# A change to a kernel

A Trainium2 kernel in raw Bass. Each change is traced through the code before it is run; then its result is given, and at the end why.

## The inputs

From the reference program:

~~~python
D_MODEL = 1024
BATCH = 1
SEQ = 512
DEPTH = 1
GRID_W = 64
CTX_LEN = 256
NORM_EPS = 1e-6
N_MOD = 6
NA_HEADS = 16
NA_HEAD_DIM = 64
NA_WIDTH = NA_HEADS * NA_HEAD_DIM
NA_KH = 8
NA_KW = 16
ROPE_BASE = 10000.0
SSD_WIDTH = 2 * D_MODEL
SSD_HEAD_DIM = 64
SSD_HEADS = SSD_WIDTH // SSD_HEAD_DIM
SSD_GROUPS = 4
SSD_STATE = 128
SSD_CONV = 5
SSD_CHUNK = 128
SSD_XBC = SSD_WIDTH + 2 * SSD_GROUPS * SSD_STATE
N_EXPERTS = 16
EXPERT_FF = 2048
EC_CAPACITY_FACTOR = 2
IN_COLS = 3 * NA_WIDTH + SSD_WIDTH + SSD_XBC + 2 * SSD_HEADS + 2 * D_MODEL
RW_HEADS = 8
RW_HEAD_DIM = 64
RW_DIM = RW_HEADS * RW_HEAD_DIM
W_LORA = 64
A_LORA = 64
G_LORA = 128
GN_EPS = 64e-5
MLA_HEADS = 8
QK_NOPE = 64
QK_ROPE = 32
V_HEAD = 64
Q_LORA = 384
KV_LORA = 256
ROPE_THETA = 10000.0
Q_BLOCK = 128
N_GROUPS = 4
EXPERTS_PER_GROUP = 8
N_EXPERTS_2 = N_GROUPS * EXPERTS_PER_GROUP
TOP_K = 2
D_EXPERT = 256
EXPERT_BLOCK = 256
RW_COLS = 3 * RW_DIM + W_LORA + A_LORA + G_LORA
GATE_COLS = 2 * D_MODEL
def setup_inputs(seed=0):
    out = dict(first_inputs(seed))
    for name, value in second_inputs(seed + 1).items():
        if name != "x":
            out[name + "_2"] = value
    return out
def setup_inputs(seed=0):
    import zlib
    import numpy as np
    out = dict(_drawn_inputs(seed))
    spreads = {}
    factors = {'norm_post_ffn': 3.226,
     'na_rpb': 6.68,
     'rw_w_up_2': 30.433,
     'rw_k_k_2': 20.048,
     'rw_k_a_2': 12.867,
     'rw_gn_w_2': 20.608,
     'rw_gn_b_2': 23.609,
     'mla_g_qa_2': 4.077,
     'mla_g_kva_2': 4.847,
     'moe_b_group_2': 17.904,
     'moe_b_router_2': 19.22,
     'final_norm_g_2': 7.696,
     'ffn_norm_g_2': 5.316}
    for name, (base, spread) in spreads.items():
        noise = np.random.default_rng([zlib.crc32(name.encode()), seed]).standard_normal(out[name].shape)
        drawn = base * np.exp(spread * noise) if base else spread * noise
        out[name] = jnp.asarray(drawn.astype(out[name].dtype))
    for name, factor in factors.items():
        out[name] = (out[name] * factor).astype(out[name].dtype)
    return out
~~~

## The kernel

This version passes the check below. Parts that the changes do not touch are left out, as marked.

~~~python
from contextlib import ExitStack
import numpy as np
import concourse.bass as bass
from concourse import mybir
P = 128
D = 1024
KD = D // P
L = 512
LT = L // P
CTX = 256
CT_TILES = CTX // P
EPS = 1e-6
# ... lines 13 to 19 left out
HD = 64
GRID_W = 64
GRID_H = L // GRID_W
WIN_W = 16
N_DR = 2 * GRID_H - 1
N_DC = 2 * WIN_W - 1
# ... lines 26 to 37 left out
RPB_PAD = 64
# ... lines 39 to 42 left out
RW_D = 512
# ... lines 44 to 47 left out
MLA_QK = 96
MLA_NOPE = 64
# ... lines 50 to 82 left out
        first = (d % (HD // 2)) < half
# ... lines 84 to 121 left out
CONST_GROUPS = {"all": ("ident", "na_cos"), "na": ("na_cos", "rw_mid"), "rw": ("rw_mid", "mla_swap"), "mla": ("mla_swap", "idx4"),
                "moe": ("idx4", None)}
class Steps:
    def __init__(self, eng, sem, start=0):
        self.eng, self.sem, self.start, self.n = eng, sem, start, 0
# ... lines 127 to 130 left out
class Kernel:
    def __init__(self, nc, dram):
        self.nc, self.dram = nc, dram
        self.offsets, self.n_constants = constant_offsets()
        self.loaded = {}
# ... lines 136 to 138 left out
def load_constants(k, scope, group):
    first, last = CONST_GROUPS[group]
# ... lines 141 to 147 left out
def stage(k, label):
    ctx = ExitStack()
# ... lines 150 to 152 left out
        k.nc.all_engine_barrier(sem_only=True)
    ctx.callback(retire)
    def sb(name, shape, dt=F32):
        return ctx.enter_context(k.nc.sbuf_tensor(f"{label}_{name}", shape, dt))
    def ps(name, shape):
        return ctx.enter_context(k.nc.psum_tensor(f"{label}_{name}", shape, F32))
    def sem(name):
        sems.append(k.nc.alloc_semaphore(f"{label}_{name}"))
        return sems[-1]
    return ctx, sb, ps, sem
def load(k, label, moves):
    ctx, sb, ps, sem = stage(k, label)
    with ctx:
        moved = sem("moved")
        block = ctx.enter_context(k.nc.Block())
        @block.sync
        def _(sp):
# ... lines 170 to 178 stand in the diff
        if xn is None:
            xn = sb("xn", [P, nt, D])
        square = sb("square", [P, D])
        ss = sb("ss", [P, nt])
        rstd = sb("rstd", [P, nt])
        pt = ps("pt", [P, 4, 512])
# ... lines 185 to 190 stand in the diff
            for t in range(nt):
                link(act.activation(square[:, :], x[:, t, :], ACT.Square, accum_out=ss[:, t:t + 1]))
            act.activation(rstd[:, :], ss[:, :], ACT.Sqrt, scale=1.0 / D, bias=k.const("eps")).then_inc(root_ready, 1)
        @block.vector
        def _(dve):
            link = Steps(dve, dve_step)
            dve.wait_ge(root_ready, 1)
            link(dve.reciprocal(rstd[:, :], rstd[:, :]))
            for t in range(nt):
                dve.tensor_scalar(xn[:, t, :], x[:, t, :], rstd[:, t:t + 1], None, ALU.mult).then_inc(row_ready, 1)
# ... lines 201 to 217 left out
def transpose_rows(k, label, x, nt, nf, xT, scale=None):
    nc = k.nc
    ctx, sb, ps, sem = stage(k, label)
# ... lines 221 to 223 left out
        block = ctx.enter_context(nc.Block())
# ... lines 225 to 243 left out
class WeightsAhead:
    def __init__(self, k, scope, name):
# ... lines 246 to 249 left out
        for b in range(2):
            sems.append(k.nc.alloc_semaphore(f"{name}_loaded{b}"))
        self.loaded, self.count, self.pending = sems, 0, None
    def buffer(self, b, kt, width):
        return self.tile[:, b, 0:kt * width].rearrange("p (k n) -> p k n", n=width)
    def load_first(self, sp, b, w, kt, width):
        source = w.rearrange("(k p) n -> p k n", p=P)[:, :, b * width:(b + 1) * width]
        sp.dma_start(self.buffer(b, kt, width), source).then_inc(self.loaded[b], 16)
        self.pending = (kt, width)
    def start(self, w, kt, width):
        ctx, sb, ps, sem = stage(self.k, f"{self.name}_start")
        with ctx:
            block = ctx.enter_context(self.k.nc.Block())
            @block.sync
# ... lines 264 to 270 stand in the diff
        if ahead is None:
            tile = sb("wt", [P, 2, kt, width])
            wt = [tile[:, b] for b in range(2)]
            loaded, before, coming = [sem("loaded0"), sem("loaded1")], 0, None
        else:
            wt = [ahead.buffer(b, kt, width) for b in range(2)]
# ... lines 277 to 279 left out
        extra = [sb(n, s) for n, s in buffers]
        product_ready, product_taken = sem("product_ready"), sem("product_taken")
        out_step = sem("out_step")
        block = ctx.enter_context(nc.Block())
# ... lines 284 to 288 left out
        def _(sp):
# ... lines 290 to 292 left out
            if pairs > 1:
                with sp.Fori(1, pairs) as i:
                    for b in range(2):
                        sp.wait_ge(product_ready, (2 * i + (b - 1)) * per)
                        sp.dma_start(wt[b], w_view[:, :, bass.ds((2 * i + b) * width, width)]).then_inc(loaded[b], 16)
            if then is not None:
                for b in range(2):
                    sp.wait_ge(product_ready, (n_chunks - 1 + b) * per)
                    ahead.load_first(sp, b, *then)
        @block.tensor
        def _(pe):
            with pe.Fori(0, pairs) as i:
                for b in range(2):
                    pe.wait_ge(loaded[b], 16 * i + (before + 16))
                    for g, (stat, mov, rows, cols, _) in enumerate(groups(wt[b], 2 * i + b)):
                        bank = (b * per + g) % 4
                        pe.wait_ge(product_taken, (2 * i + b) * per + (g + 1))
                        for j in range(kt):
                            last = pe.matmul(acc[0:rows, bank, 0:cols], stat(j), mov(j), start=(j == 0), stop=(j == kt - 1))
# ... lines 312 to 317 stand in the diff
                    for g, (_, _, rows, cols, place) in enumerate(groups(wt[b], 2 * i + b)):
                        eng.wait_ge(product_ready, (2 * i + b) * per + (g + 1))
                        product = acc[0:rows, (b * per + g) % 4, 0:cols]
# ... lines 321 to 338 left out
    ctx, sb, ps, sem = stage(k, label)
    with ctx:
        rows = sb("rows", [P, len(sets), P])
        pt = ps("pt", [P, len(sets), 512])
        loaded, ready, taken = [sem(f"loaded{i}") for i in range(len(sets))], sem("ready"), sem("taken")
        block = ctx.enter_context(nc.Block())
        sizes = [sum(v.shape[0] for v in vectors) for vectors, cols in sets]
        @block.sync
        def _(sp):
            for i, (vectors, cols) in enumerate(sets):
                a = 0
                for v in vectors:
                    sp.dma_start(rows[a:a + v.shape[0], i, :], v).then_inc(loaded[i], 16)
                    a += v.shape[0]
        @block.tensor
        def _(pe):
            for i, (vectors, cols) in enumerate(sets):
                pe.wait_ge(loaded[i], 16 * len(vectors))
                pe.transpose(pt[:, i, 0:sizes[i]], rows[0:sizes[i], i, :], k.const("ident", sizes[i])[:, 0:sizes[i]]).then_inc(ready, 1)
        @block.vector
        def _(dve):
            for i, (vectors, cols) in enumerate(sets):
                dve.wait_ge(ready, i + 1)
                dve.tensor_copy(cols[:, 0:sizes[i]], pt[:, i, 0:sizes[i]]).then_inc(taken, 1)
            dve.wait_ge(taken, len(sets))
V_BADA, V_PREMIX, V_POSTMIX, V_PREFFN, V_POSTFFN, V_C, V_CCTX, V_CONVB = 0, 48, 56, 64, 72, 80, 88, 96
SH1, SC1, GA1, SH2, SC2, GA2 = (KD * i for i in range(6))
def modulations(k, vec, mod, scales, gains):
    nc = k.nc
    CHUNK = 4 * P
    pairs = 6 * D // CHUNK // 2
    ctx, sb, ps, sem = stage(k, "ada")
    with ctx:
        cs = sb("silu", [P, KD, 32])
        wt = sb("wt", [P, 2, KD, CHUNK])
        rows = sb("rows", [P, 2, P])
        acc, pt = ps("acc", [P, 2, 512]), ps("pt", [P, 2, 512])
        loaded = [sem("loaded0"), sem("loaded1")]
        cleared, silued, product_ready, rows_ready, flipped, taken = (sem(x) for x in ("cleared", "silued", "product_ready", "rows_ready", "flipped", "taken"))
        block = ctx.enter_context(nc.Block())
        w_view = k.dram["w_ada"][0].rearrange("(k p) n -> p k n", p=P)
        @block.sync
        def _(sp):
            with sp.Fori(0, pairs) as i:
                for b in range(2):
                    sp.wait_ge(product_ready, 2 * i + (b + 1))
                    sp.dma_start(wt[:, b], w_view[:, :, bass.ds((2 * i + b) * CHUNK, CHUNK)]).then_inc(loaded[b], 16)
        @block.scalar
        def _(act):
            act.wait_ge(cleared, 1)
            act.activation(cs[:, :, 0], vec[:, V_C:V_C + KD], ACT.Silu).then_inc(silued, 1)
            act.activation(cs[:, :, 1], vec[:, V_CCTX:V_CCTX + KD], ACT.Silu).then_inc(silued, 1)
# ... lines 391 to 418 left out
    ctx, sb, ps, sem = stage(k, "ada_b")
    with ctx:
        step = sem("step")
        block = ctx.enter_context(nc.Block())
# ... lines 423 to 432 left out
def spread_columns(k, label, cols, rows, moves=()):
    nc = k.nc
    ctx, sb, ps, sem = stage(k, label)
# ... lines 436 to 438 left out
        diag_ready, rows_ready, taken, moved = sem("diag_ready"), sem("rows_ready"), sem("taken"), sem("moved")
        block = ctx.enter_context(nc.Block())
        if moves:
            @block.sync
            def _(sp):
                for dst, src in moves:
                    sp.dma_start(dst, src).then_inc(moved, 16)
                sp.wait_ge(moved, 16 * len(moves))
        @block.vector
        def _(dve):
            dve.tensor_tensor(diag[:, :, :], k.const("ident").unsqueeze(1).to_broadcast([P, KD, P]),
                              cols.unsqueeze(2).to_broadcast([P, KD, P]), ALU.mult).then_inc(diag_ready, 1)
            dve.wait_ge(rows_ready, 1)
            dve.tensor_copy(rows, bank[:, :, :].rearrange("p b n -> p (b n)")).then_inc(taken, 1)
            dve.wait_ge(taken, 1)
        @block.tensor
        def _(pe):
            pe.wait_ge(diag_ready, 1)
            for h in range(2):
                last = pe.matmul(bank[:, h, :], k.const("ones"), diag[:, 4 * h:4 * h + 4, :].rearrange("p j n -> p (j n)"), start=True, stop=True)
            last.then_inc(rows_ready, 1)
def rotate(k, q, key):
    nc = k.nc
    ctx, sb, ps, sem = stage(k, "rope")
# ... lines 463 to 466 left out
        swapped, turned_ready, scaled, done = sem("swapped"), sem("turned_ready"), sem("scaled"), sem("done")
        block = ctx.enter_context(nc.Block())
        @block.tensor
        def _(pe):
            for n, (x, j) in enumerate(jobs):
                if n >= 4:
                    pe.wait_ge(turned_ready, n - 3)
                pe.matmul(bank[:, n % 4, :], k.const("na_swap"), x[:, j, :], start=True, stop=True).then_inc(swapped, 1)
        @block.gpsimd
        def _(pool):
            for n, (x, j) in enumerate(jobs):
                pool.wait_ge(swapped, n + 1)
                pool.tensor_tensor(x[:, j, :], x[:, j, :], k.const("na_cos"), ALU.mult).then_inc(scaled, 1)
        @block.vector
        def _(dve):
            def add(n):
                x, j = jobs[n]
                dve.wait_ge(turned_ready, n + 1)
                dve.wait_ge(scaled, n + 1)
                dve.tensor_tensor(x[:, j, :], x[:, j, :], turned[:, n % 2, :], ALU.add).then_inc(done, 1)
# ... lines 487 to 497 left out
    ctx, sb, ps, sem = stage(k, "na")
# ... lines 499 to 516 left out
        block = ctx.enter_context(nc.Block())
# ... lines 518 to 528 left out
        def _(pool):
            for i in range(TURNS):
                pool.wait_ge(bias_loaded[i], 16 * 2 * TURN)
                for h in range(TURN * i, TURN * (i + 1)):
                    b = bias[:, h, :].rearrange("p (m c) -> p m c", c=GRID_W)
                    pool.tensor_tensor(b, b, mask, ALU.add).then_inc(masked, 1)
# ... lines 535 to 622 left out
def conv_silu(k, label, hT, hcT, pads, tile0, n_tiles, vec, taps, xw, xcw, targets, ahead, then_tile=None):
# ... lines 624 to 651 left out
    ctx, sb, ps, sem = stage(k, label + "_t")
# ... lines 653 to 655 left out
        block = ctx.enter_context(nc.Block())
        jobs = []
        for tile, rows, rows_c, col in targets:
# ... lines 659 to 663 left out
        def _(act):
            for j in range(n_tiles):
                b = vec[:, V_CONVB + tile0 + j:V_CONVB + tile0 + j + 1]
                act.activation(xw[:, j, :], xw[:, j, :], ACT.Silu, bias=b).then_inc(silued, 1)
                act.activation(xcw[:, j, :], xcw[:, j, :], ACT.Silu, bias=b).then_inc(silued, 1)
            act.wait_ge(silued, 2 * n_tiles)
# ... lines 670 to 679 left out
        def _(dve):
            for n, (tile, src, nt, rows, col) in enumerate(jobs):
                dve.wait_ge(flipped, n + 1)
                dve.tensor_copy(rows[:, :, col:col + P],
                                bank[:, n % 4, 0:nt * P].rearrange("p (t c) -> p t c", c=P)).then_inc(taken, 1)
# ... lines 685 to 687 left out
    ctx, sb, ps, sem = stage(k, "dt")
# ... lines 689 to 695 left out
        loaded, ready, step, act_step = sem("loaded"), sem("ready"), sem("step"), sem("act_step")
        exp_in, exp_out, ln_in, a_ready, sums_ready, done = (sem(x) for x in ("exp_in", "exp_out", "ln_in", "a_ready", "sums_ready", "done"))
        block = ctx.enter_context(nc.Block())
        @block.sync
        def _(sp):
            sp.dma_start(w[:, :, :], k.dram["w_in"][0][:, COL_DT:COL_DT + 64].rearrange("(k p) n -> p k n", p=P)).then_inc(loaded, 16)
            for i, d in enumerate(("fwd", "bwd")):
                sp.dma_start(bias[:, 32 * i:32 * i + 32], k.dram["ssd_dt_bias_" + d][0:1, :].to_broadcast([P, 32])).then_inc(loaded, 16)
                sp.dma_start(a_log[:, 32 * i:32 * i + 32], k.dram["ssd_a_log_" + d][0:1, :].to_broadcast([P, 32])).then_inc(loaded, 16)
# ... lines 705 to 757 left out
    ctx, sb, ps, sem = stage(k, "ssd")
# ... lines 759 to 782 left out
        block = ctx.enter_context(nc.Block())
        def tile(u):
            return u[2] if u[0] else LT + u[2]
# ... lines 786 to 848 left out
        def _(act):
            for m in range(len(mains)):
                act.wait_ge(seg_ready, m + 1)
                if m >= 2:
                    act.wait_ge(diag_ready, m - 1)
                act.activation(lx[:, m % 2].rearrange("p (b h) l -> p b (h l)", b=2), seg[:, :, :], ACT.Exp).then_inc(exped, 1)
# ... lines 855 to 893 left out
def ssd_gate_norm(k, y, xs, z, skip):
    nc = k.nc
    ctx, sb, ps, sem = stage(k, "gatenorm")
    GW = SSD_W // SSD_G
    n = LT * SSD_G
    with ctx:
# ... lines 900 to 902 left out
        skipped_ready, gated, squared, step, act_step, normed = (sem(x) for x in ("skipped_ready", "gated", "squared", "step", "act_step", "normed"))
        block = ctx.enter_context(nc.Block())
# ... lines 905 to 932 left out
def gated_branch(k, label, w_gate, hT, w, feats, inT, uT, add, ahead, then=None):
    nc = k.nc
    with ExitStack() as outer:
# ... lines 936 to 940 left out
        width = min(512, KD * 512 // feats)
        project(k, label + "_g", w_gate, KD, 512, 2, gate_groups, sigmoid, engine="scalar", ahead=ahead, then=(w, feats, width))
        per = width // P
        def groups(wt, c):
            return [(lambda j, m=m: wt[:, j, m * P:(m + 1) * P], lambda j: inT[:, j, :], P, L, at(uT, per * c + m)) for m in range(per)]
        def merge(dve, link, product, place, c, g, extra):
            s = at(gate, per * c + g)
            if not add:
                return dve.tensor_tensor(place, product, s, ALU.mult)
# ... lines 950 to 968 stand in the diff
            for t in range(LT):
                link(act.activation(square[:, :], branch[:, t, :], ACT.Square, accum_out=ss[:, t:t + 1]))
            act.activation(rstd[:, :], ss[:, :], ACT.Sqrt, scale=1.0 / D, bias=k.const("eps")).then_inc(root_ready, 1)
        @block.vector
        def _(dve):
# ... lines 974 to 983 stand in the diff
    dump = dump or (lambda name, ap: None)
    def vectors(*names):
# ... lines 986 to 993 left out
    def tile(scope, name, shape):
        return scope.enter_context(nc.sbuf_tensor(name, shape, F32))
# ... lines 996 to 1000 left out
    with ExitStack() as outer:
        uT = tile(outer, "uT", [P, KD, L])
        with ExitStack() as mid:
            hT = tile(mid, "hT", [P, KD, L])
# ... lines 1005 to 1039 left out
            with ExitStack() as s:
# ... lines 1041 to 1070 left out
                with ExitStack() as s1:
# ... lines 1072 to 1074 left out
                    project(k, "p_z", w_z, KD, 512, 4,
                            lambda wt, c: [(lambda j, t=t: hT[:, j, t * P:(t + 1) * P], lambda j: wt[:, j, :], P, 512,
                                            z[:, t, bass.ds(c * 512, 512)]) for t in range(LT)],
# ... lines 1078 to 1093 stand in the diff
        done = sem("done")
        block = ctx.enter_context(k.nc.Block())
        @block.vector
        def _(dve):
            for t in tiles:
                dve.memset(t, 0.0).then_inc(done, 1)
            dve.wait_ge(done, len(tiles))
# ... lines 1101 to 1104 left out
class ExpertWeights:
    def __init__(self, k, scope, label, gate_up, down):
        sems = []
        scope.callback(lambda: (k.nc.clear_and_free_semaphores(sems), k.nc.all_engine_barrier(sem_only=True)))
        self.k, self.label, self.gate_up, self.down = k, label, gate_up, down
# ... lines 1110 to 1125 left out
        ctx, sb, ps, sem = stage(self.k, f"{self.label}_start")
# ... lines 1127 to 1129 left out
            def _(sp):
                for b in range(2):
                    self.load_gate_up(sp, b, 0, b)
                    self.load_down(sp, b, 0, b)
# ... lines 1134 to 1136 left out
    ctx, sb, ps, sem = stage(k, label)
# ... lines 1138 to 1155 left out
        block = ctx.enter_context(nc.Block())
# ... lines 1157 to 1317 left out
def choose_tokens(k, h2T, w, rank, aff):
    nc = k.nc
    ctx, sb, ps, sem = stage(k, "choose")
    E = EC_E
    with ctx:
# ... lines 1323 to 1326 left out
        scored, exp_in, exp_out, aff_ready, wide_ready, chosen_T, back, chosen_ready, counted, step = (
            sem(x) for x in ("scored", "exp_in", "exp_out", "aff_ready", "wide_ready", "chosen_T", "back", "chosen_ready", "counted", "step"))
        block = ctx.enter_context(nc.Block())
# ... lines 1330 to 1350 left out
        def _(act):
            act.wait_ge(exp_in, 1)
            act.activation(aff[:, :, :], aff[:, :, :], ACT.Exp).then_inc(exp_out, 1)
        @block.vector
        def _(dve):
# ... lines 1356 to 1372 left out
            dve.tensor_copy(chosen[:, :, :].rearrange("p t e -> p (t e)"), score[:, 0:LT * E]).then_inc(chosen_ready, 1)
            dve.wait_ge(counted, 1)
# ... lines 1375 to 1381 stand in the diff
    def tile(scope, name, shape):
# ... lines 1383 to 1389 stand in the diff
        def down(e, s):
            return expert_weights(k.dram["w_exp_down"], e)[s * EXPERT_SET:(s + 1) * EXPERT_SET, :]
        with ExitStack() as s:
# ... lines 1393 to 1399 stand in the diff
            with ExitStack() as s1:
                h2T = tile(s1, "ec_h2T", [P, KD, L])
                norm_transpose(k, "ec_norm", x, LT, h2T, sc, sh, xn=xn)
                choose_tokens(k, h2T, w_router, rank, aff)
                dump("ec_rank", rank)
            clear(k, "ec_clear", [out[:, :, :]])
            run_experts(k, "ec", EC_E, EC_FF, weights, xn, rank, aff, sc, sh, out)
# ... lines 1407 to 1414 stand in the diff
def rw_lora(k, hT, mu_cols, lw, a, g):
    nc = k.nc
    ctx, sb, ps, sem = stage(k, "lora")
    c0 = 3 * RW_D
    with ctx:
# ... lines 1420 to 1423 left out
        late = sb("late", [P, 2, L + 1])
# ... lines 1425 to 1428 left out
        loaded, ready, mixed, squashed, up_ready, up_taken, pre, done, step = (
            sem(x) for x in ("loaded", "ready", "mixed", "squashed", "up_ready", "up_taken", "pre", "done", "step"))
        block = ctx.enter_context(nc.Block())
# ... lines 1432 to 1455 left out
        def _(dve):
# ... lines 1457 to 1471 left out
            dve.wait_ge(done, 2)
            link(dve.tensor_scalar(lw[:, :, :], lw[:, :, :], -float(np.exp(-0.5)), None, ALU.mult))
        @block.scalar
        def _(act):
# ... lines 1476 to 1479 left out
            act.activation(lw[:, :, :], lw[:, :, :], ACT.Sigmoid).then_inc(done, 1)
            act.activation(a[:, :, :], a[:, :, :], ACT.Sigmoid).then_inc(done, 1)
def rw_shift(k, z):
    nc = k.nc
    n = 3 * RW_D
# ... lines 1485 to 1507 stand in the diff
    ctx, sb, ps, sem = stage(k, "scaled")
    S3 = [P, LT, RW_H, 64]
    with ctx:
# ... lines 1511 to 1517 left out
        loaded, cum_ready, cum_taken, ss_ready, root_ready, now_ready, before_ready, inv_ready, ends_ready, d_ready, step = (
            sem(x) for x in ("loaded", "cum_ready", "cum_taken", "ss_ready", "root_ready", "now_ready", "before_ready", "inv_ready", "ends_ready", "d_ready", "step"))
        block = ctx.enter_context(nc.Block())
# ... lines 1521 to 1526 left out
        def _(sp):
            for dst, name in ((k_k, "rw_k_k_2"), (k_a, "rw_k_a_2")):
                sp.dma_start(dst[:, :], k.dram[name][0:1, :].to_broadcast([P, RW_D])).then_inc(loaded, 16)
            sp.dma_start(r_k[:, :], k.dram["rw_r_k_2"].rearrange("a h d -> a (h d)").to_broadcast([P, RW_D])).then_inc(loaded, 16)
# ... lines 1531 to 1585 left out
    ctx, sb, ps, sem = stage(k, "rw_t")
# ... lines 1587 to 1589 left out
        block = ctx.enter_context(nc.Block())
# ... lines 1591 to 1600 left out
        def _(dve):
            for n, (p, t) in enumerate(jobs):
                if n % 2 == 0:
                    dve.wait_ge(flipped, n + 1)
                    dve.tensor_copy(T4[:, p, t].rearrange("p i n -> p (i n)"), bank[:, n % 4, :]).then_inc(taken[0], 1)
        @block.scalar
        def _(act):
            for n, (p, t) in enumerate(jobs):
                if n % 2:
                    act.wait_ge(flipped, n + 1)
                    act.activation(T4[:, p, t].rearrange("p i n -> p (i n)"), bank[:, n % 4, :], ACT.Copy).then_inc(taken[1], 1)
def rw_solve(k, z, Q, K, B, T4, GT, MT, N, y):
    nc = k.nc
    ctx, sb, ps, sem = stage(k, "solve")
# ... lines 1615 to 1625 left out
        block = ctx.enter_context(nc.Block())
# ... lines 1627 to 1774 left out
    ctx, sb, ps, sem = stage(k, "states")
    with ctx:
        S = sb("S", [P, RW_CH, RW_PAIRS, 64])
        nxt = ps("nxt", [P, 2, 512])
        out = ps("out", [P, 4, 512])
        moved, s_ready, y_ready, y_done, step = (sem(x) for x in ("moved", "s_ready", "y_ready", "y_done", "step"))
        block = ctx.enter_context(nc.Block())
# ... lines 1782 to 1830 left out
    ctx, sb, ps, sem = stage(k, "rw_fin")
# ... lines 1832 to 1835 left out
        loaded, var_ready, root_ready, bonus_ready, step = (sem(x) for x in ("loaded", "var_ready", "root_ready", "bonus_ready", "step"))
        block = ctx.enter_context(nc.Block())
# ... lines 1838 to 1844 left out
        def _(sp):
            sp.dma_start(gn_w[:, :], k.dram["rw_gn_w_2"][0:1, :].to_broadcast([P, RW_D])).then_inc(loaded, 16)
            sp.dma_start(gn_b[:, :], k.dram["rw_gn_b_2"][0:1, :].to_broadcast([P, RW_D])).then_inc(loaded, 16)
        @block.gpsimd
        def _(pool):
            for t in range(LT):
                v = z[:, t, 2 * RW_D:3 * RW_D]
                pool.tensor_tensor(heads(v), heads(v), spread(bonus, t), ALU.mult).then_inc(bonus_ready, 1)
        @block.scalar
        def _(act):
            act.wait_ge(var_ready, 1)
            act.activation(var[:, :, :], var[:, :, :], ACT.Sqrt, scale=1.0 / 64, bias=k.const("gn_eps")).then_inc(root_ready, 1)
# ... lines 1857 to 1875 left out
def mla_rows(k, down, qn, kvn, cT, sT, krT):
    nc = k.nc
    ctx, sb, ps, sem = stage(k, "mla_rows")
    H = MLA_ROPE // 2
# ... lines 1880 to 1892 left out
        loaded, reduced, sined, root_ready, table_ready, flipped, step, act_step = (
            sem(x) for x in ("loaded", "reduced", "sined", "root_ready", "table_ready", "flipped", "step", "act_step"))
        block = ctx.enter_context(nc.Block())
# ... lines 1896 to 1898 left out
        def _(sp):
            sp.dma_start(pos_i[:, :], k.dram["positions_2"].rearrange("a (t p) -> p (a t)", p=P),
                         allow_slow_non_contiguous=True).then_inc(loaded, 16)
# ... lines 1902 to 1956 left out
    ctx, sb, ps, sem = stage(k, "mla_up")
# ... lines 1958 to 1963 left out
        loaded, q_ready, raw_ready, swapped, turned_ready, q_done, k_ready, k_taken, kr_ready, v_ready, v_taken, pool_step = (
            sem(x) for x in ("loaded", "q_ready", "raw_ready", "swapped", "turned_ready", "q_done", "k_ready", "k_taken", "kr_ready", "v_ready", "v_taken", "pool_step"))
        block = ctx.enter_context(nc.Block())
        @block.sync
        def _(sp):
            sp.dma_start(wq[:, :, :], k.dram["mla_w_q_up_2"][0].rearrange("(k p) n -> p k n", p=P)).then_inc(loaded, 16)
            sp.dma_start(wkv[:, :, :], k.dram["mla_w_kv_up_2"][0].rearrange("(k p) n -> p k n", p=P)).then_inc(loaded, 16)
        @block.gpsimd
        def _(pool):
            for h in range(MLA_H):
                pool.tensor_copy(kT[MLA_NOPE:MLA_QK, h, :], krT[MLA_NOPE:MLA_QK, :]).then_inc(kr_ready, 1)
            pool.wait_ge(kr_ready, MLA_H)
# ... lines 1976 to 2032 left out
    ctx, sb, ps, sem = stage(k, "mla")
# ... lines 2034 to 2039 left out
        scored, masked, topped, exped, flipped, flip_taken, valued, normed, step = (
            sem(x) for x in ("scored", "masked", "topped", "exped", "flipped", "flip_taken", "valued", "normed", "step"))
        block = ctx.enter_context(nc.Block())
# ... lines 2043 to 2119 left out
def latent_attention(k, hT, o, w_down, ahead, then):
    nc = k.nc
    vec2 = k.second
    def tile(scope, name, shape):
        return scope.enter_context(nc.sbuf_tensor(name, shape, F32))
    with ExitStack() as s:
        load_constants(k, s, "mla")
        qT, kT, v = tile(s, "mla_qT", [MLA_QK, MLA_H, L]), tile(s, "mla_kT", [MLA_QK, MLA_H, L]), tile(s, "mla_v", [P, LT, MLA_H * 64])
        with ExitStack() as s1:
            cT, sT, krT = (tile(s1, n, [MLA_QK, L]) for n in ("mla_cT", "mla_sT", "mla_krT"))
            qnT, kvnT = tile(s1, "mla_qnT", [P, 3, L]), tile(s1, "mla_kvnT", [P, 2, L])
            with ExitStack() as s2:
# ... lines 2132 to 2134 left out
                project_rows(k, "p_mla", w_down, KD, hT, down, 2, n // 2, ahead=ahead, then=then)
                mla_rows(k, down, qn, kvn, cT, sT, krT)
                transpose_rows(k, "mla_qn_t", qn, LT, 3, qnT, vec2[:, W2_QA:W2_QA + 3])
# ... lines 2138 to 2144 stand in the diff
    w_in = k.dram["w_in_2"][0]
    def tile(scope, name, shape):
        return scope.enter_context(nc.sbuf_tensor(name, shape, F32))
# ... lines 2148 to 2154 left out
    with ExitStack() as outer:
        uT = tile(outer, "u2T", [P, KD, L])
        with ExitStack() as mid:
            hT, y = tile(mid, "h2mT", [P, KD, L]), tile(mid, "rw_y", [P, LT, RW_D])
            with ExitStack() as s:
                z = tile(s, "rw_z", [P, LT, 3 * RW_D])
# ... lines 2161 to 2169 stand in the diff
                with ExitStack() as s1:
                    Q, R, K_, B = (tile(s1, n, [P, LT, RW_D]) for n in ("rw_Q", "rw_R", "rw_K", "rw_B"))
                    D_next = tile(s1, "rw_D", [P, RW_PAIRS, RW_CH])
# ... lines 2173 to 2187 left out
            with ExitStack() as s:
                yT = tile(s, "rw_yT", [P, RW_D // P, L])
                transpose_rows(k, "rw_y_t", y, LT, RW_D // P, yT)
                gated_branch(k, "rw_br", w_gate_rw, hT, k.dram["w_branch_rw_2"][0], RW_D // P, yT, uT, add=False, ahead=ahead,
                             then=(w_down, KD, n_down // 2))
            with ExitStack() as s:
# ... lines 2194 to 2219 stand in the diff
    E, G, N = HM_E, HM_G, HM_G + HM_E
    with ctx:
        w, bias = sb("w", [P, KD, N]), sb("bias", [P, N])
# ... lines 2223 to 2232 left out
        loaded, scored, exp_in, exp_out, gap_in, gap_out, chosen_ready, counted, step = (
            sem(x) for x in ("loaded", "scored", "exp_in", "exp_out", "gap_in", "gap_out", "chosen_ready", "counted", "step"))
        block = ctx.enter_context(nc.Block())
        @block.sync
        def _(sp):
            for name, a, n in (("group", 0, G), ("router", G, E)):
                sp.dma_start(w[:, :, a:a + n], k.dram[f"moe_w_{name}_2"][0].rearrange("(k p) n -> p k n", p=P)).then_inc(loaded, 16)
                sp.dma_start(bias[:, a:a + n], k.dram[f"moe_b_{name}_2"][0:1, :].to_broadcast([P, n])).then_inc(loaded, 16)
# ... lines 2241 to 2256 left out
        def _(act):
            act.wait_ge(exp_in, 1)
            act.activation(prob[:, :, :], prob[:, :, :], ACT.Exp).then_inc(exp_out, 1)
            act.wait_ge(gap_in, 1)
            act.activation(share[:, 1, :], share[:, 1, :], ACT.Exp).then_inc(gap_out, 1)
# ... lines 2262 to 2311 left out
def next_round(k, rank):
    ctx, sb, ps, sem = stage(k, "hm_next")
    with ctx:
        done = sem("done")
        block = ctx.enter_context(k.nc.Block())
        @block.vector
        def _(dve):
            dve.tensor_scalar(rank[:, :, :], rank[:, :, :], -float(SLOTS), None, ALU.add).then_inc(done, 1)
            dve.wait_ge(done, 1)
def final_norm(k, x, y_out):
    nc = k.nc
    ctx, sb, ps, sem = stage(k, "final")
    with ctx:
        square, gain, y = sb("square", [P, D]), sb("gain", [P, D]), sb("y", [P, LT, D])
        ss, rstd = sb("ss", [P, LT]), sb("rstd", [P, LT])
        loaded, stored, root_ready, row_ready, act_step, step = (sem(x) for x in ("loaded", "stored", "root_ready", "row_ready", "act_step", "step"))
        block = ctx.enter_context(nc.Block())
        out_rows = rows_view(y_out)
        @block.sync
        def _(sp):
            sp.dma_start(gain[:, :], k.dram["final_norm_g_2"].unsqueeze(0).to_broadcast([P, D])).then_inc(loaded, 16)
            for t in range(LT):
                sp.wait_ge(row_ready, t + 1)
                sp.dma_start(out_rows[:, t, :], y[:, t, :]).then_inc(stored, 16)
            sp.wait_ge(stored, 16 * LT)
        @block.scalar
        def _(act):
            link = Steps(act, act_step)
            for t in range(LT):
                link(act.activation(square[:, :], x[:, t, :], ACT.Square, accum_out=ss[:, t:t + 1]))
            act.activation(rstd[:, :], ss[:, :], ACT.Sqrt, scale=1.0 / D, bias=k.const("eps")).then_inc(root_ready, 1)
        @block.vector
        def _(dve):
            link = Steps(dve, step)
            dve.wait_ge(root_ready, 1)
            dve.wait_ge(loaded, 16)
# ... lines 2348 to 2362 stand in the diff
            scale = vec2[:, W2_FFN:W2_FFN + KD]
            with ExitStack() as s1:
# ... lines 2365 to 2373 left out
            with nc.Fori(0, n_rounds):
                with ExitStack() as s1:
                    weights = ExpertWeights(k, s1, "hm", gate_up, lambda e, s: expert_weights(k.dram["moe_w_down_2"], e))
# ... lines 2377 to 2385 stand in the diff
        load_constants(k, everything, "all")
# ... lines 2387 to 2397 stand in the diff
    nc = bacc.Bacc("TRN2", target_bir_lowering=False, num_devices=1)
    laid_out = {n: np.ascontiguousarray(a) for n, a in inputs.items()}
    laid_out["rpb_padded"] = np.pad(np.asarray(inputs["na_rpb"]).reshape(-1), RPB_PAD)
    laid_out["constants"] = np.concatenate(list(constant_blocks().values()), 1)
    dram = {n: nc.dram_tensor(f"in_{n}", a.shape, mybir.dt.from_np(a.dtype), kind="ExternalInput").ap() for n, a in laid_out.items()}
# ... lines 2403 to 2406 left out
~~~

## The check

Each version is built for the chip and then run in the instruction-level simulator with its race detector on. The run must end, and the outputs must be finite and agree with the reference within bounds. A version can fail by a data race, a semaphore race, a deadlock, NaN or inf, wrong values, a read of memory that it has not written, or a refusal by the build. The simulator fills memory that was never written with NaN and refuses most reads of bytes that still belong to an earlier tile.

## Change 1, to the kernel above

~~~diff
--- before.py
+++ after.py
@@ -170,9 +170,26 @@
             for dst, src in moves:
                 sp.dma_start(dst, src).then_inc(moved, 16)
             sp.wait_ge(moved, 16 * len(moves))
+class Residual:
+    def __init__(self, k, name):
+        self.k, self.name = k, name
+        self.scope = ExitStack()
+        self.tile = self.scope.enter_context(k.nc.sbuf_tensor(name, [P, LT, D], F32, side="right"))
+        self.loaded, self.stored = k.nc.alloc_semaphore(f"{name}_loaded"), k.nc.alloc_semaphore(f"{name}_stored")
+    def start_load(self, src):
+        ctx, sb, ps, sem = stage(self.k, f"{self.name}_load")
+        with ctx:
+            block = ctx.enter_context(self.k.nc.Block())
+            @block.sync
+            def _(sp):
+                sp.dma_start(self.tile[:, :, :], rows_view(src)).then_inc(self.loaded, 16)
+    def free(self):
+        self.k.nc.clear_and_free_semaphores([self.loaded, self.stored])
+        self.k.nc.all_engine_barrier(sem_only=True)
+        self.scope.close()
 def rows_view(x):
     return x[0].rearrange("(t p) d -> p t d", p=P)
-def norm_transpose(k, label, x, nt, xT, scale_cols, shift_cols=None, xn=None):
+def norm_transpose(k, label, x, nt, xT, scale_cols, shift_cols=None, xn=None, stored=None):
     nc = k.nc
     ctx, sb, ps, sem = stage(k, label)
     with ctx:
@@ -185,6 +202,10 @@
         act_step, dve_step = sem("act_step"), sem("dve_step")
         root_ready, row_ready, tile_ready, tile_free = sem("root_ready"), sem("row_ready"), sem("tile_ready"), sem("tile_free")
         block = ctx.enter_context(nc.Block())
+        if stored is not None:
+            @block.sync
+            def _(sp):
+                sp.wait_ge(stored, 16 * nt)
         @block.scalar
         def _(act):
             link = Steps(act, act_step)
@@ -264,7 +285,7 @@
             def _(sp):
                 for b in range(2):
                     self.load_first(sp, b, w, kt, width)
-def project(k, label, w, kt, width, n_chunks, groups, evacuate=None, engine="vector", link_steps=0, buffers=(), ahead=None, then=None):
+def project(k, label, w, kt, width, n_chunks, groups, evacuate=None, engine="vector", link_steps=0, buffers=(), ahead=None, then=None, first=None):
     nc = k.nc
     ctx, sb, ps, sem = stage(k, label)
     with ctx:
@@ -312,6 +333,8 @@
                         last.then_inc(product_ready, 1)
         def take(eng):
             eng.sem_inc(product_taken, 4)
+            if first is not None:
+                first(eng)
             with eng.Fori(0, pairs) as i:
                 link = Steps(eng, out_step, i * (2 * per * link_steps))
                 for b in range(2):
@@ -950,19 +973,36 @@
             link(dve.tensor_tensor(s, product, s, ALU.mult))
             return dve.tensor_tensor(place, place, s, ALU.add)
         project(k, label + "_b", w, feats, width, D // width, groups, merge, link_steps=1 if add else 0, ahead=ahead, then=then)
+def project_rows_onto(k, label, w, kt, xT, residual, n_chunks, ahead):
+    x = residual.tile
+    def groups(wt, c):
+        return [(lambda j, t=t: xT[:, j, t * P:(t + 1) * P], lambda j: wt[:, j, :], P, 512, x[:, t, bass.ds(c * 512, 512)])
+                for t in range(LT)]
+    def add(dve, link, product, place, c, g, extra):
+        return dve.tensor_tensor(place, place, product, ALU.add)
+    def wait_loaded(dve):
+        dve.wait_ge(residual.loaded, 16)
+    project(k, label, w, kt, 512, n_chunks, groups, add, ahead=ahead, first=wait_loaded)
 def project_rows(k, label, w, kt, xT, out, n_chunks, width=512, ahead=None, then=None):
     def groups(wt, c):
         return [(lambda j, t=t: xT[:, j, t * P:(t + 1) * P], lambda j: wt[:, j, :], P, width, out[:, t, bass.ds(c * width, width)])
                 for t in range(LT)]
     project(k, label, w, kt, width, n_chunks, groups, ahead=ahead, then=then)
-def add_normed(k, label, x, branch, gain_rows):
+def add_normed(k, label, x, branch, gain_rows, x_loaded=None, store=None):
     nc = k.nc
     ctx, sb, ps, sem = stage(k, label)
     with ctx:
         square = sb("square", [P, D])
         ss, rstd = sb("ss", [P, LT]), sb("rstd", [P, LT])
-        root_ready, act_step, step = sem("root_ready"), sem("act_step"), sem("step")
-        block = ctx.enter_context(nc.Block())
+        root_ready, act_step, step, added = sem("root_ready"), sem("act_step"), sem("step"), sem("added")
+        block = ctx.enter_context(nc.Block())
+        if store is not None:
+            place, stored = store
+            @block.sync
+            def _(sp):
+                for t in range(LT):
+                    sp.wait_ge(added, t + 1)
+                    sp.dma_start(rows_view(place)[:, t, :], x[:, t, :]).then_inc(stored, 16)
         @block.scalar
         def _(act):
             link = Steps(act, act_step)
@@ -974,10 +1014,13 @@
             link = Steps(dve, step)
             dve.wait_ge(root_ready, 1)
             link(dve.reciprocal(rstd[:, :], rstd[:, :]))
+            if x_loaded is not None:
+                dve.wait_ge(x_loaded, 16)
             for t in range(LT):
                 link(dve.scalar_tensor_tensor(branch[:, t, :], branch[:, t, :], rstd[:, t:t + 1], gain_rows, ALU.mult, ALU.mult))
-                link(dve.tensor_tensor(x[:, t, :], x[:, t, :], branch[:, t, :], ALU.add))
-def first_mixer(k, x_in, x_out, dump=None):
+                dve.tensor_tensor(x[:, t, :], x[:, t, :], branch[:, t, :], ALU.add).then_inc(added, 1)
+            dve.wait_ge(added, LT)
+def first_mixer(k, x_in, dump=None):
     nc = k.nc
     vec, taps, mod, scales, gains, gnorm = k.first
     w_in = k.dram["w_in"][0]
@@ -1078,16 +1121,18 @@
                             lambda act, link, product, place, c, g, extra: act.activation(place, product, ACT.Silu), engine="scalar",
                             ahead=ahead, then=(w_gate, KD, 512))
                     ssd_gate_norm(k, y, xs, z, skip)
+                k.residual = Residual(k, "x1")
+                k.residual.start_load(x_in)
                 yT = xs[:, :, :].rearrange("p a (b n) -> p (a b) n", n=L)
                 transpose_rows(k, "y_t", y, LT, SSD_W // P, yT, gnorm)
                 gated_branch(k, "ssd_br", w_gate, hT, k.dram["w_branch_ssd"][0], SSD_W // P, yT, uT, add=True, ahead=ahead,
                              then=(k.dram["w_out"][0], KD, 512))
                 dump("uT", uT)
-                x, mix, gain_rows = tile(s, "x1", [P, LT, D]), tile(s, "mix", [P, LT, D]), tile(s, "gain1", [P, D])
-                spread_columns(k, "gain1s", gains[:, 0, :], gain_rows[:, :], [(x[:, :, :], rows_view(x_in))])
+                x = k.residual.tile
+                mix, gain_rows = tile(s, "mix", [P, LT, D]), tile(s, "gain1", [P, D])
+                spread_columns(k, "gain1s", gains[:, 0, :], gain_rows[:, :])
                 project_rows(k, "p_out", k.dram["w_out"][0], KD, uT, mix, 2, ahead=ahead)
-                add_normed(k, "add1", x, mix, gain_rows[:, :])
-                load(k, "x1_store", [(rows_view(x_out), x[:, :, :])])
+                add_normed(k, "add1", x, mix, gain_rows[:, :], x_loaded=k.residual.loaded)
 def clear(k, label, tiles):
     ctx, sb, ps, sem = stage(k, label)
     with ctx:
@@ -1375,7 +1420,7 @@
             dve.wait_ge(chosen_ready, 1)
             link(dve.tensor_tensor(rank[:, :, :].rearrange("p t e -> p (t e)"), count[:, 0:LT * E],
                                    chosen[:, :, :].rearrange("p t e -> p (t e)"), ALU.mult))
-def first_experts(k, x_in, x_out, dump=None):
+def first_experts(k, x_out, dump=None):
     nc = k.nc
     vec, taps, mod, scales, gains, gnorm = k.first
     dump = dump or (lambda name, ap: None)
@@ -1383,7 +1428,7 @@
         return scope.enter_context(nc.sbuf_tensor(name, shape, F32))
     with ExitStack() as outer:
         out = tile(outer, "ec_out", [P, LT, D])
-        x = tile(outer, "ec_x", [P, LT, D])
+        x = k.residual.tile
         def gate_up(e, s, dst):
             return [(dst[:, :, half, :], expert_weights(k.dram[name], e)[:, s * EXPERT_SET:(s + 1) * EXPERT_SET].rearrange("(k p) n -> p k n", p=P))
                     for half, name in enumerate(("w_exp_gate", "w_exp_up"))]
@@ -1393,7 +1438,7 @@
             xn = tile(s, "ec_xn", [P, LT, D])
             rank, aff = tile(s, "ec_rank", [P, LT, EC_E]), tile(s, "ec_aff", [P, LT, EC_E])
             w_router = tile(s, "ec_router", [P, KD, EC_E])
-            load(k, "ec_load", [(x[:, :, :], rows_view(x_in)), (w_router[:, :, :], k.dram["w_router"][0].rearrange("(k p) n -> p k n", p=P))])
+            load(k, "ec_load", [(w_router[:, :, :], k.dram["w_router"][0].rearrange("(k p) n -> p k n", p=P))])
             weights = ExpertWeights(k, s, "ec", gate_up, down)
             weights.start()
             sc, sh = scales[:, 2 * KD:3 * KD], mod[:, SH2:SH2 + KD, 0]
@@ -1407,8 +1452,7 @@
         dump("ec_out", out)
         gain_rows = tile(outer, "gain2", [P, D])
         spread_columns(k, "gain2s", gains[:, 1, :], gain_rows[:, :])
-        add_normed(k, "add2", x, out, gain_rows[:, :])
-        load(k, "x2_store", [(rows_view(x_out), x[:, :, :])])
+        add_normed(k, "add2", x, out, gain_rows[:, :], store=(x_out, k.residual.stored))
 W2_MIX, W2_FFN, W2_QA, W2_KVA, W2_MU = 0, 8, 16, 19, 21
 RW_CH = L // RW_C
 RW_PAIRS = RW_H // 2
@@ -1485,23 +1529,32 @@
     ctx, sb, ps, sem = stage(k, "shift")
     with ctx:
         mu, late = sb("mu", [P, n]), sb("late", [P, LT, n])
-        cleared, loaded, shifted, late_ready, step = (sem(x) for x in ("cleared", "loaded", "shifted", "late_ready", "step"))
+        cleared, loaded, step = (sem(x) for x in ("cleared", "loaded", "step"))
+        moved = [sem(f"moved{t}") for t in range(LT)]
         block = ctx.enter_context(nc.Block())
         @block.sync
         def _(sp):
             sp.dma_start(mu[:, :], k.dram["rw_mu_2"][0:1, 0:n].to_broadcast([P, n])).then_inc(loaded, 16)
-            sp.dma_start(late[1:P, :, :], z[0:P - 1, :, :]).then_inc(loaded, 16)
-            sp.dma_start(late[0:1, 1:LT, :], z[P - 1:P, 0:LT - 1, :]).then_inc(loaded, 16)
+            for t in range(LT):
+                sp.dma_start(late[1:P - 15, t, :], z[0:P - 16, t, :]).then_inc(moved[t], 16)
+                sp.dma_start(late[P - 15:P, t, :].rearrange("p (a n) -> p a n", a=16),
+                             z[P - 16:P - 1, t, :].rearrange("p (a n) -> p a n", a=16)).then_inc(moved[t], 16)
+                if t:
+                    sp.dma_start(late[0:1, t, :].rearrange("p (a n) -> p a n", a=16),
+                                 z[P - 1:P, t - 1, :].rearrange("p (a n) -> p a n", a=16)).then_inc(moved[t], 16)
             sp.wait_ge(cleared, 1)
         @block.vector
         def _(dve):
             link = Steps(dve, step)
             dve.memset(late[0:1, 0, :], 0.0).then_inc(cleared, 1)
-            dve.wait_ge(loaded, 48)
+            dve.wait_ge(loaded, 16)
             dve.wait_ge(cleared, 1)
             for t in range(LT):
+                dve.wait_ge(moved[t], 48 if t else 32)
                 link(dve.tensor_tensor(late[:, t, :], late[:, t, :], z[:, t, :], ALU.subtract))
                 link(dve.tensor_tensor(late[:, t, :], late[:, t, :], mu[:, :], ALU.mult))
+                if t + 1 < LT:
+                    dve.wait_ge(moved[t + 1], 48)
                 link(dve.tensor_tensor(z[:, t, :], z[:, t, :], late[:, t, :], ALU.add))
 def rw_scaled(k, z, lw, a, Q, R, K, B, D_next, bonus):
     nc = k.nc
@@ -2138,7 +2191,7 @@
                 transpose_rows(k, "mla_kvn_t", kvn, LT, 2, kvnT, vec2[:, W2_KVA:W2_KVA + 2])
             mla_up(k, qnT, kvnT, cT, sT, krT, qT, kT, v)
         causal_attention(k, qT, kT, v, o)
-def second_mixer(k, x_in, x_out, dump=None):
+def second_mixer(k, x_in, dump=None):
     nc = k.nc
     dump = dump or (lambda name, ap: None)
     vec2 = k.second
@@ -2161,9 +2214,8 @@
                 with ExitStack() as s1:
                     ahead = WeightsAhead(k, s1, "ahead_rkv")
                     ahead.start(w_rkv, KD, 384)
-                    rows = tile(s1, "x2_rows", [P, LT, D])
-                    load(k, "x2r_load", [(rows[:, :, :], rows_view(x_in))])
-                    norm_transpose(k, "x2_norm", rows, LT, hT, vec2[:, W2_MIX:W2_MIX + KD])
+                    norm_transpose(k, "x2_norm", k.residual.tile, LT, hT, vec2[:, W2_MIX:W2_MIX + KD], stored=k.residual.stored)
+                    k.residual.free()
                     project_rows(k, "p_rkv", w_rkv, KD, hT, z, 4, 384, ahead=ahead)
                 g, bonus = tile(s, "rw_g", [P, LT, RW_D]), tile(s, "rw_bonus", [P, LT, RW_H])
                 load_constants(k, s, "rw")
@@ -2194,26 +2246,13 @@
                 o = tile(s, "mla_o", [P, LT, MLA_H * 64])
                 latent_attention(k, hT, o, w_down, ahead, (w_gate_mla, KD, 512))
                 dump("y_mla", o)
+                k.residual = Residual(k, "x3")
+                k.residual.start_load(x_in)
                 oT = tile(s, "mla_oT", [P, 4, L])
                 transpose_rows(k, "mla_o_t", o, LT, 4, oT)
                 gated_branch(k, "mla_br", w_gate_mla, hT, k.dram["w_branch_mla_2"][0], 4, oT, uT, add=True, ahead=ahead,
                              then=(k.dram["w_out_2"][0], KD, 512))
-            with ExitStack() as s:
-                x, mix = tile(s, "x3", [P, LT, D]), tile(s, "mix2", [P, LT, D])
-                load(k, "x3_load", [(x[:, :, :], rows_view(x_in))])
-                project_rows(k, "p_out2", k.dram["w_out_2"][0], KD, uT, mix, 2, ahead=ahead)
-                add_rows(k, "add3", x, mix)
-                load(k, "x3_store", [(rows_view(x_out), x[:, :, :])])
-def add_rows(k, label, x, y):
-    ctx, sb, ps, sem = stage(k, label)
-    with ctx:
-        done = sem("done")
-        block = ctx.enter_context(k.nc.Block())
-        @block.vector
-        def _(dve):
-            for t in range(LT):
-                dve.tensor_tensor(x[:, t, :], x[:, t, :], y[:, t, :], ALU.add).then_inc(done, 1)
-            dve.wait_ge(done, LT)
+            project_rows_onto(k, "p_out2", k.dram["w_out_2"][0], KD, uT, k.residual, 2, ahead)
 def choose_experts(k, h3T, rank, gate, rounds):
     nc = k.nc
     ctx, sb, ps, sem = stage(k, "hm_choose")
@@ -2348,15 +2387,14 @@
             link(dve.reciprocal(rstd[:, :], rstd[:, :]))
             for t in range(LT):
                 dve.scalar_tensor_tensor(y[:, t, :], x[:, t, :], rstd[:, t:t + 1], gain[:, :], ALU.mult, ALU.mult).then_inc(row_ready, 1)
-def second_experts(k, x_in, y_out, dump=None):
+def second_experts(k, y_out, dump=None):
     nc = k.nc
     vec2 = k.second
     dump = dump or (lambda name, ap: None)
     def tile(scope, name, shape, dt=F32):
         return scope.enter_context(nc.sbuf_tensor(name, shape, dt))
     with ExitStack() as outer:
-        out = tile(outer, "hm_out", [P, LT, D])
-        load(k, "hm_load", [(out[:, :, :], rows_view(x_in))])
+        out = k.residual.tile
         with ExitStack() as s:
             xn = tile(s, "hm_xn", [P, LT, D])
             rank, gate, rounds = tile(s, "hm_rank", [P, LT, HM_E]), tile(s, "hm_gate", [P, LT, HM_E]), tile(s, "hm_rounds", [P, 1], I32)
@@ -2377,9 +2415,10 @@
                     run_experts(k, "hm", HM_E, HM_FF, weights, xn, rank, gate, scale, None, out)
                 next_round(k, rank)
         final_norm(k, out, y_out)
+        k.residual.free()
 def two_blocks(nc, dram, out):
     k = Kernel(nc, dram)
-    between = [nc.dram_tensor(f"between_{i}", [1, L, D], F32, kind="Internal").ap() for i in range(3)]
+    between = nc.dram_tensor("between", [1, L, D], F32, kind="Internal").ap()
     def tile(scope, name, shape):
         return scope.enter_context(nc.sbuf_tensor(name, shape, F32))
     with ExitStack() as everything:
@@ -2387,11 +2426,11 @@
         with ExitStack() as first:
             k.first = tuple(tile(first, n, s) for n, s in (("vec", [P, 120]), ("taps", [P, 120]), ("mod", [P, 48, 2]),
                                                            ("scales", [P, 3 * KD]), ("gains", [P, 2, KD]), ("gnorm", [P, 16])))
-            first_mixer(k, dram["x"], between[0])
-            first_experts(k, between[0], between[1])
+            first_mixer(k, dram["x"])
+            first_experts(k, between)
         k.second = tile(everything, "vec_second", [P, 40])
-        second_mixer(k, between[1], between[2])
-        second_experts(k, between[2], out)
+        second_mixer(k, between)
+        second_experts(k, out)
 def kernel(**inputs):
     import concourse.bacc as bacc
     from concourse.bass_utils import run_bass_kernel_spmd as run
~~~

### Trace

1. The hunks, in diff order.
- `Residual`: a `[P, LT, D]` F32 tile with `side="right"`, 16 KiB per partition, plus semaphores `loaded` and `stored`; `start_load` issues one unwaited DMA; `free` clears, barriers, closes.
- `norm_transpose`: optional SP wait on `stored`.
- `project`: optional `first(eng)` before the evacuation loop.
- `project_rows_onto`: adds PSUM products into the residual tile.
- `add_normed`: new `added`, optional `x_loaded` wait, optional row-by-row store.
- `first_mixer`: x1 is prefetched and the store is gone. `first_experts`: the x load is gone and the store goes through `stored`.
- `rw_shift`: two z DMAs become 11, on `moved[t]`.
- `second_mixer`: the reload is gone, x1 is freed, x3 is prefetched and accumulated; `add_rows` is removed.
- `second_experts` uses the residual; `two_blocks` keeps one DRAM tensor.

2. `Residual.start_load`. Its stage leaves with the DMA in flight. Could the retirement clear the semaphore under it? `loaded` comes from `nc.alloc_semaphore`, not from the stage's `sem`, so it is outside that list. The printed `WeightsAhead.start` has the same shape: a block that only starts DMAs on longer-lived semaphores. The destination stays allocated because the residual has its own `ExitStack`.

3. First reads of x1. Between `start_load` and `add1`, the printed calls touch `y`, `yT`, `uT`, `mix` and `gain_rows`, not x. In `add_normed` the first x access is the tensor_tensor of row 0, after `dve.wait_ge(x_loaded, 16)`. One DMA increments `loaded` by 16, so 16 is the full count. ACT reads `branch`, not x. The removed move in `spread_columns` took its wait along; this new wait stands in its place, and `moves=()` skips the SP block.

4. `added`. The multiply into `branch[:, t]` stays under `link`; the add now increments `added` without `link`. Does the add need the multiply's completion? The body of `Steps.__call__` is left out, but this linked pair was the ordering before and the linked side is unchanged. For t=0 the add makes `added` 1; the next multiply writes `branch[:, 1]`, which add 0 does not touch, and rows of x are disjoint. At t=3 `added` is 4, and DVE waits for 4. Each value is attached to an engine instruction, so it signals completion.

5. Store of x1. SP waits `added >= t+1` and then stores row t. Increments arrive in order 1 to 4, because ACT and DVE queues are FIFO. `stored` reaches 64 only when all four rows have landed. Who could overwrite x1 while the store reads? `x2_norm` has `xn is None` and writes its own `xn`; ACT and DVE only read x1. Its SP waits `stored` at `16 * nt` = 64, the complete total. Concurrent reads do no harm.

6. `k.residual.free()` follows the `x2_norm` block and its retirement barrier. `loaded` was waited on by DVE in add1, `stored` by SP in x2_norm; both waits precede the clear through barriers. ACT's Square reads are chained to `root_ready`, and the DVE reads end in `row_ready`, whose consumer (lines 201 to 217) is left out. The tile is closed only after another barrier.

7. The DRAM tensor `between`. Its only writer is the add2 store; its only reader is the x3 load, issued by SP. The Trainium skill's DMA page warns that two DMAs on one queue are not ordered and that the full completion count is what orders them. SP waited for 64 in x2_norm, well before the x3 load.

8. `project_rows_onto`. `n_chunks` = 2 gives `pairs` = 1 and `per` = 4. DVE adds 4 to `product_taken`, waits `loaded >= 16`, then loops. For b=0, g=0..3 use banks 0..3 and columns 0..511 of rows t=0..3. For b=1 the banks repeat and the columns are 512..1023. TensorE for (b=1, g=0) waits `product_taken >= 5`, which needs the first evacuation. Each x element is read and written once, so no add depends on another. The operands are SBUF and one PSUM tensor, and the output is fp32 SBUF; the PSUM page permits one PSUM tensor input on VectorE. The callback has the same seven arguments as `merge`. `link_steps` is 0 and `add` never calls `link`. The pending weights are `(KD, 512)`, which match.

9. Was anything lost with `add_rows` and the hm load? The new tile holds x + product, the same value. `project`'s tail is partly left out; its former output `mix` was also read by the next stage, so its final waits, whatever they are, carry the same duty.

10. `rw_shift` shapes. `late[1:113]` takes `z[0:112]`: 112 rows. `late[113:128]` takes `z[112:127]`: 15 rows, each 1536 = 16 × 96. `late[0, t]` takes `z[127, t-1]` for t = 1..3. Together with the memset of `late[0, 0]`, all 128 partitions of each t are written, with no overlap. Both rearranged sides step inside one partition's row, so dim 0 alone carries partitions.

11. `rw_shift` ordering. `moved[0]` totals 32 and `moved[1..3]` total 48; every wait takes the full total, so no partial count can pass. Before `z[:, 0]` is written, DVE has waited `moved[0]` = 32 (readers of z[0:127, 0]) and `moved[1]` = 48 (reader of z[127, 0]). At t=1 it waits `moved[2]`. At t=3 no later DMA reads `z[127, 3]`, and `moved[3]` covers the rest. `loaded` now has one DMA, 16. `shifted` and `late_ready` appear nowhere else in the printed function.

12. Space. During `ssd_br` the residual adds 16 KiB beside a gate of at most uT's size. The old add1 stage held x, mix, gain and square, 40 KiB, over the same outer tiles; the new add1 holds the same. The x2 residual replaces `rows`, and the ec and hm residuals replace `ec_x` and `hm_out`. The x3 tile during `mla_br` sits beside small tiles, with z already closed.

13. Final free: x3's `loaded` was waited on in p_out2, `stored` is unused, and final_norm's stores read `y`. No fault was found. The riskiest access is the in-place write of `z[:, t]` while the shift DMAs of row t+1 still read `z[127, t]`; `dve.wait_ge(moved[t + 1], 48)` closes it. The forecast is a pass, with residual doubt over left-out lines and the right-side allocation.

Verdict before the run: it passes the check (chance of passing: 83 in 100).

### Result

The version passed the check. It also gave the right result on a Trainium2 chip.

## Why change 1 passed

A near version failed with a data race:

~~~text
RaceCondition: Single-core race (core 0)
WRITE(rw_z) without proper synchronization with prior op READ(rw_z) that updates shift_moved1 to 48, but this WRITE only waited on shift_moved1 >= 0 since its last clear or decrement (1463 increments before that are not counted). The prior op is SDMA packets on HWDGE queue of SP (qSPDynamicHW) engines 0,1,2,3,4,5,6,7,8,9,10,11,12,13,14,15 (#514 on engine 0).
[cut]
~~~

From that version to this one:

~~~diff
--- before.py
+++ after.py
@@ -1554,4 +1554,6 @@
                 link(dve.tensor_tensor(late[:, t, :], late[:, t, :], z[:, t, :], ALU.subtract))
                 link(dve.tensor_tensor(late[:, t, :], late[:, t, :], mu[:, :], ALU.mult))
+                if t + 1 < LT:
+                    dve.wait_ge(moved[t + 1], 48)
                 link(dve.tensor_tensor(z[:, t, :], z[:, t, :], late[:, t, :], ALU.add))
 def rw_scaled(k, z, lw, a, Q, R, K, B, D_next, bonus):
~~~

The easiest place to break is `rw_shift`, which updates `z` in place while DMAs still copy shifted rows out of it. Partition 0 of `late` for t+1 comes from `z[P - 1:P, t - 1, :]` taken at that next index, so partition 127 of row t. That read counts on `moved[t + 1]`, not on `moved[t]`. Before writing `z[:, 0, :]`, DVE has passed `moved[0]` at 32, which covers only the two reads within row 0. The added `dve.wait_ge(moved[t + 1], 48)` covers the third DMA of row 1: three DMAs of 16 each, so 48 is the whole total. Row 3 has no next row and needs no such wait.

The near version lacks only that wait. Its message names a write of `rw_z` against a read that brings `shift_moved1` to 48, with the write having waited only for 0. Without the added line only the write at t=0 comes before a wait on `moved[1]`, so that is `z[:, 0, :]` against the copy into `late[0:1, 1, :]`; the engines 0 to 15 fit its split into 16 pieces.

The deciding rule is in the Trainium skill's DMA page: only the full semaphore count says a DMA is done. The message applies it to a read that must finish before an overwrite.

The trace in hindsight. The forecast was right. Step 11 decided it: `moved[0]` = 32 and `moved[1]` = 48 precede the write of `z[:, 0]`; step 13 named the same line as the riskiest access, which the near version's run bears out. Recounted: 2 + 3 × 3 = 11 DMAs, 112 + 15 + 1 = 128 partitions, 16 × 96 = 1536, four stores of 16 = 64. Step 4 leaned on the unprinted `Steps` body, steps 6 and 9 on unprinted tails, and step 12 on the unprinted gate shape and unprinted tiles. Its "small tiles" beside x3 is loose: `uT` and `hT`, 16 KiB each, are live there too. The pass settles the doubts on space and right-side allocation, and reports no race in those tails.

To carry over. When one DMA wait is split into a semaphore per row and the source is updated in place, list every DMA that reads each source row, including those counted on the next row's semaphore. Check that the write waits for all their full totals.
